# A change to a kernel

A Trainium2 kernel in Tile for eight cores. Each change is traced through the code before it is run; then its result is given, and at the end why.

## The reference

~~~python
import math
import jax
import jax.numpy as jnp
from jax import lax
import numpy as np
D_MODEL = 2048
BATCH = 1
SEQ = 256
DEPTH = 2
N_MIXERS = 2
N_ATTN_LAYERS = (DEPTH + 1) // 2
N_CONV_LAYERS = DEPTH // 2
HEAD_DIM = 128
N_HEADS = D_MODEL // HEAD_DIM
N_KV_HEADS = 4
N_REP = N_HEADS // N_KV_HEADS
IDX_HEADS = 16
IDX_DIM = 64
TOPK_MAX = 256
Q_BLOCK = 128
CONV_WIDTH = 3
FFN_HIDDEN = int(math.ceil(8 * D_MODEL / 3 / 256) * 256)
ROPE_THETA = 10000.0
RMS_EPS = 1e-6
Q_COLS = N_HEADS * HEAD_DIM
KV_COLS = N_KV_HEADS * HEAD_DIM
QI_COLS = IDX_HEADS * IDX_DIM
ATTN_IN_COLS = Q_COLS + 2 * KV_COLS + QI_COLS + IDX_DIM + IDX_HEADS
ATTN_SPLITS = (Q_COLS, Q_COLS + KV_COLS, Q_COLS + 2 * KV_COLS,
               Q_COLS + 2 * KV_COLS + QI_COLS, Q_COLS + 2 * KV_COLS + QI_COLS + IDX_DIM)
kernel_name = "hybrid_dsa_shortconv_swiglu"
def _rmsnorm(x, g):
    xf = x.astype(jnp.float32)
    y = xf * lax.rsqrt(jnp.mean(xf * xf, axis=-1, keepdims=True) + RMS_EPS)
    return (y * g.astype(jnp.float32)).astype(x.dtype)
def _rope_tables(seq_len, dim):
    inv_freq = 1.0 / (ROPE_THETA ** (jnp.arange(0, dim, 2, dtype=jnp.float32) / dim))
    ang = jnp.arange(seq_len, dtype=jnp.float32)[:, None] * inv_freq[None, :]
    return jnp.cos(ang)[None, :, None, :], jnp.sin(ang)[None, :, None, :]
def _rope(x, cos, sin):
    xf = x.astype(jnp.float32)
    x1, x2 = jnp.split(xf, 2, axis=-1)
    out = jnp.concatenate([x1 * cos - x2 * sin, x2 * cos + x1 * sin], axis=-1)
    return out.astype(x.dtype)
def _dsa_mixer(h, w_in, q_norm, k_norm, w_out):
    B, S, _ = h.shape
    proj = h @ w_in
    q, k, v, qi, ki, wi = jnp.split(proj, ATTN_SPLITS, axis=-1)
    q = q.reshape(B, S, N_HEADS, HEAD_DIM)
    k = k.reshape(B, S, N_KV_HEADS, HEAD_DIM)
    v = v.reshape(B, S, N_KV_HEADS, HEAD_DIM)
    qi = qi.reshape(B, S, IDX_HEADS, IDX_DIM)
    ki = ki.reshape(B, S, 1, IDX_DIM)
    cos_h, sin_h = _rope_tables(S, HEAD_DIM)
    cos_i, sin_i = _rope_tables(S, IDX_DIM)
    q = _rope(_rmsnorm(q, q_norm), cos_h, sin_h)
    k = _rope(_rmsnorm(k, k_norm), cos_h, sin_h)
    qi = _rope(qi, cos_i, sin_i)
    ki = _rope(ki, cos_i, sin_i)[:, :, 0, :]
    wi = wi * (IDX_HEADS ** -0.5 * IDX_DIM ** -0.5)
    topk = min(TOPK_MAX, S // 4)
    key_pos = jnp.arange(S)
    batch_idx = jnp.arange(B)[:, None, None]
    scale = HEAD_DIM ** -0.5
    def block(qb):
        start = qb * Q_BLOCK
        tq = start + jnp.arange(Q_BLOCK)
        qi_b = lax.dynamic_slice_in_dim(qi, start, Q_BLOCK, axis=1)
        wi_b = lax.dynamic_slice_in_dim(wi, start, Q_BLOCK, axis=1)
        q_b = lax.dynamic_slice_in_dim(q, start, Q_BLOCK, axis=1)
        rel = jax.nn.relu(jnp.einsum('bqhd,bsd->bqhs', qi_b, ki).astype(jnp.float32))
        idx_score = jnp.einsum('bqhs,bqh->bqs', rel, wi_b.astype(jnp.float32))
        causal = key_pos[None, None, :] <= tq[None, :, None]
        idx_score = jnp.where(causal, idx_score, -jnp.inf)
        _, sel = lax.top_k(idx_score, topk)
        k_sel = k[batch_idx, sel]
        v_sel = v[batch_idx, sel]
        q_g = q_b.reshape(B, Q_BLOCK, N_KV_HEADS, N_REP, HEAD_DIM)
        logits = jnp.einsum('bqgrd,bqkgd->bqgrk', q_g, k_sel).astype(jnp.float32) * scale
        valid = (sel <= tq[None, :, None])[:, :, None, None, :]
        p = jax.nn.softmax(jnp.where(valid, logits, -jnp.inf), axis=-1).astype(v.dtype)
        o = jnp.einsum('bqgrk,bqkgd->bqgrd', p, v_sel)
        return o.reshape(B, Q_BLOCK, N_HEADS * HEAD_DIM)
    o = lax.map(block, jnp.arange(S // Q_BLOCK))
    o = jnp.transpose(o, (1, 0, 2, 3)).reshape(B, S, N_HEADS * HEAD_DIM)
    return o @ w_out
def _shortconv_mixer(h, w_in, conv_w, w_out):
    proj = h @ w_in
    b_gate, c_gate, u = jnp.split(proj, 3, axis=-1)
    z = c_gate * u
    zp = jnp.pad(z, ((0, 0), (CONV_WIDTH - 1, 0), (0, 0)))
    y = conv_w[0] * zp[:, :-2] + conv_w[1] * zp[:, 1:-1] + conv_w[2] * zp[:, 2:]
    return (b_gate * y) @ w_out
def _swiglu(h, w_gate, w_up, w_down):
    return (jax.nn.silu(h @ w_gate) * (h @ w_up)) @ w_down
def setup_float32(seed: int = 0) -> dict:
    key = jax.random.key(0)
    ks = jax.random.split(key, 16)
    f32 = jnp.float32
    def w(k, shape, fan_in):
        return jax.random.normal(k, shape, f32) * (fan_in ** -0.5)
    def gain(k, shape):
        return 1.0 + 0.02 * jax.random.normal(k, shape, f32)
    na, nc = N_ATTN_LAYERS, N_CONV_LAYERS
    return {
        "x": jax.random.normal(ks[0], (BATCH, SEQ, D_MODEL), f32),
        "attn_norm": gain(ks[1], (na, D_MODEL)),
        "attn_w_in": w(ks[2], (na, D_MODEL, ATTN_IN_COLS), D_MODEL),
        "attn_q_norm": gain(ks[3], (na, HEAD_DIM)),
        "attn_k_norm": gain(ks[4], (na, HEAD_DIM)),
        "attn_w_out": w(ks[5], (na, N_HEADS * HEAD_DIM, D_MODEL), N_HEADS * HEAD_DIM),
        "conv_norm": gain(ks[6], (nc, D_MODEL)),
        "conv_w_in": w(ks[7], (nc, D_MODEL, 3 * D_MODEL), D_MODEL),
        "conv_w": w(ks[8], (nc, CONV_WIDTH, D_MODEL), CONV_WIDTH),
        "conv_w_out": w(ks[9], (nc, D_MODEL, D_MODEL), D_MODEL),
        "ffn_norm": gain(ks[10], (DEPTH, D_MODEL)),
        "ffn_w_gate": w(ks[11], (DEPTH, D_MODEL, FFN_HIDDEN), D_MODEL),
        "ffn_w_up": w(ks[12], (DEPTH, D_MODEL, FFN_HIDDEN), D_MODEL),
        "ffn_w_down": w(ks[13], (DEPTH, FFN_HIDDEN, D_MODEL), FFN_HIDDEN),
    }
def reference_float32(x, attn_norm, attn_w_in, attn_q_norm, attn_k_norm, attn_w_out,
              conv_norm, conv_w_in, conv_w, conv_w_out,
              ffn_norm, ffn_w_gate, ffn_w_up, ffn_w_down):
    for i in range(DEPTH):
        j = i // N_MIXERS
        if i % N_MIXERS == 0:
            x = x + _dsa_mixer(_rmsnorm(x, attn_norm[j]), attn_w_in[j], attn_q_norm[j],
                               attn_k_norm[j], attn_w_out[j])
        else:
            x = x + _shortconv_mixer(_rmsnorm(x, conv_norm[j]), conv_w_in[j], conv_w[j], conv_w_out[j])
        x = x + _swiglu(_rmsnorm(x, ffn_norm[i]), ffn_w_gate[i], ffn_w_up[i], ffn_w_down[i])
    return x
_drawn_inputs = setup_float32
def setup_float32(seed=0):
    import zlib
    import numpy as np
    out = dict(_drawn_inputs(seed))
    spreads = {}
    factors = {'attn_q_norm': 8.0, 'attn_k_norm': 8.0, 'conv_norm': 2.828, 'ffn_norm': 3.277}
    for name, (base, spread) in spreads.items():
        noise = np.random.default_rng([zlib.crc32(name.encode()), seed]).standard_normal(out[name].shape)
        drawn = base * np.exp(spread * noise) if base else spread * noise
        out[name] = jnp.asarray(drawn.astype(out[name].dtype))
    for name, factor in factors.items():
        out[name] = (out[name] * factor).astype(out[name].dtype)
    return out
def setup_inputs():
    return {k: jnp.asarray(v).astype(jnp.bfloat16) for k, v in setup_float32(0).items()}
def reference(**inputs):
    out = reference_float32(**{k: v.astype(jnp.float32) for k, v in inputs.items()})
    return jax.tree.map(lambda v: v.astype(jnp.bfloat16), out)
~~~

## The kernel

This version passes the check below.

~~~python
import numpy as np
import concourse.bass as bass
from concourse import mybir
BF = mybir.dt.bfloat16
F32 = mybir.dt.float32
ACT = mybir.ActivationFunctionType
OP = mybir.AluOpType
AX = mybir.AxisListType
G8 = [list(range(8))]
ALL = ("core_a", "core_b", "hbm")
NEG = -1.0e30
EPS = 1e-6
def input_shard_spec():
    return {
        "attn_w_out": (None, None, ALL),
        "conv_w": (None, None, ALL),
        "conv_norm": (None, ALL),
        "conv_w_out": (None, None, ALL),
        "ffn_norm": (None, ALL),
        "ffn_w_gate": (None, None, ALL),
        "ffn_w_up": (None, None, ALL),
        "ffn_w_down": (None, None, ALL),
    }
def _tables():
    def cs(dim):
        inv = 1.0 / (np.float32(10000.0) ** (np.arange(0, dim, 2, dtype=np.float32) / np.float32(dim)))
        ang = np.arange(256, dtype=np.float32)[:, None] * inv[None, :].astype(np.float32)
        return np.cos(ang).astype(np.float32), np.sin(ang).astype(np.float32)
    ch, sh = cs(128)
    ci, si = cs(64)
    tab = np.concatenate([ch, sh, ci, -si, si], axis=1)
    return np.ascontiguousarray(tab.reshape(2, 128, 224).transpose(1, 0, 2)).astype(np.float32)
def kernel(tc, ins, outs):
    nc = tc.nc
    out = outs[0]
    sync = mybir.DependencyInfo(mybir.DependencyClass.Sync, mybir.DependencyReason.DATA)
    pid = nc.sync.partition_id()
    grp = pid // 2
    wdmas = []
    ncoll = [0]
    def coll(outs_, ins_, pattern, kind, inc=16, **kw):
        ncoll[0] += 1
        with tc.collective(replica_groups=G8, shared_outs=[outs_], sems=1, stream=f"c{ncoll[0] % 12}") as cc:
            cc.remote_dma_broadcast_einops(outs_, ins_, remote_sem=cc.sems[0], **{kind: pattern}, **kw)
            cc.wait_inc(cc.sems[0], inc, acquire=[outs_])
    def wload(dst, src, depth=3, slow=False):
        d = nc.sync.dma_start(out=dst, in_=src, allow_slow_non_contiguous=True) if slow else \
            nc.sync.dma_start(out=dst, in_=src)
        if len(wdmas) >= depth:
            tc.add_manual_dep(d.ins, wdmas[-depth].ins.name, sync, reason="throttle")
        wdmas.append(d)
        return d
    with (
        tc.sbuf_pool(name="const", bufs=1) as cp,
        tc.sbuf_pool(name="wts", bufs=1) as wp,
        tc.sbuf_pool(name="act", bufs=1) as ap,
        tc.psum_pool(name="psum", bufs=1) as pp,
        tc.manual_schedule(engines={mybir.EngineType.PE, mybir.EngineType.Activation, mybir.EngineType.DVE}),
    ):
        def ps(tag, bufs, dtype=F32, name=None):
            n = 512 if dtype == F32 else 1024
            return pp.tile([128, n], dtype, tag=tag, bufs=bufs, name=name or tag)
        tab_d = nc.inline_tensor(_tables(), name="ropetab")
        wsel_d = nc.inline_tensor(np.ascontiguousarray(np.broadcast_to(np.eye(16, dtype=np.float32), (128, 16, 16))),
                                  name="headpick")
        idn_d = nc.inline_tensor(np.eye(128, dtype=np.float32), name="identity")
        fill = cp.tile([128, 512], BF, name="fill")
        nc.vector.memset(fill[:], 0.0)
        gains = cp.tile([28, 128], BF, name="gains")
        nc.scalar.dma_start(out=gains[0:16, :], in_=ins["attn_norm"][0].rearrange("(k p) -> k p", p=128))
        ident_b = cp.tile([128, 128], BF, name="ident_b")
        ident_f = cp.tile([128, 128], F32, name="ident_f")
        nc.scalar.dma_start(out=ident_f[:], in_=idn_d[:])
        ones_f = cp.tile([128, 128], F32, name="ones_f")
        nc.vector.memset(ones_f[:], 1.0)
        pfill = pp.tile([128, 512], F32, name="pfill")
        def keep_warm(n, after=None):
            for _ in range(n):
                i = nc.tensor.matmul(pfill[:], lhsT=fill[:, 0:128], rhs=fill[:], start=True, stop=True)
                if after is not None:
                    tc.add_manual_dep(i.ins, after.ins.name, sync, reason="pace")
        keep_warm(8)
        caus_b = cp.tile([128, 128], BF, name="caus_b")
        nc.gpsimd.memset(caus_b[:], 0.0)
        nc.gpsimd.affine_select(out=caus_b[:], in_=caus_b[:], pattern=[[-1, 128]], compare_op=OP.is_ge,
                                fill=NEG, base=0, channel_multiplier=1)
        nc.vector.tensor_copy(ident_b[:], ident_f[:])
        mhalf = cp.tile([128, 3], F32, name="mhalf")
        nc.vector.memset(mhalf[:], -0.5)
        warm = cp.tile([128, 4], F32, name="warm")
        nc.scalar.activation(warm[:, 0:3], mhalf[:], ACT.Exp)
        wsend = cp.tile([128, 2], BF, name="wsend")
        nc.vector.memset(wsend[:], 0.0)
        wrecv = cp.tile([128, 8, 2], BF, name="wrecv")
        coll(wrecv[:], wsend[:], "R p f -> S p R f", "repeat")
        gT = cp.tile([128, 28], F32, name="gT")
        agf = gT[:, 0:16]
        fg = gT[:, 16:20].rearrange("p (l j) -> p l j", l=2)
        cg = gT[:, 20:22]
        cwf = gT[:, 22:28].rearrange("p (w j) -> p w j", w=3)
        m_t = [cp.tile([128, 6, 128], BF, name=f"m{t}") for t in range(2)]
        wo = wp.tile([128, 16, 256], BF, name="wo")
        def gu_tiles(layer, cs=range(8)):
            return ([wp.tile([128, 2, 768], BF, tag="gua", bufs=8, name=f"gua{layer}_{c}") for c in cs],
                    [wp.tile([128, 2, 704], BF, tag="gub", bufs=8, name=f"gub{layer}_{c}") for c in cs])
        def dn_tiles(layer):
            return ([wp.tile([128, 5, 256], BF, tag="dn", bufs=8, name=f"dn{layer}_{r}") for r in range(8)],
                    wp.tile([128, 4, 256], BF, tag="dnx", bufs=1, name=f"dnx{layer}"))
        def load_gu(layer, tiles):
            for half, a, b, u in ((0, 0, 384, 384), (1, 384, 704, 384)):
                for c in range(8):
                    for o, w in ((0, "ffn_w_gate"), (u, "ffn_w_up")):
                        wload(tiles[half][c][:, :, o:o + b - a],
                              ins[w][layer, c * 256:(c + 1) * 256, a:b].rearrange("(k p) f -> p k f", p=128), 4)
        def load_dn(layer, tiles):
            full, rest = tiles
            w = ins["ffn_w_down"][layer]
            for r in range(8):
                d = nc.sync.dma_start(out=rest[16 * r:16 * r + 16],
                                      in_=w[r * 704 + 640:(r + 1) * 704, :].rearrange("(j p) f -> p j f", p=16))
                if r == 0:
                    tc.add_manual_dep(d.ins, wdmas[-4].ins.name, sync, reason="throttle")
            for r in range(8):
                wload(full[r][:], w[r * 704:r * 704 + 640, :].rearrange("(i p) f -> p i f", p=128), 2 + layer)
        xres = ap.tile([128, 2, 256], F32, name="xres")
        def newton_rsqrt(v, n, tagp, pool):
            I32 = mybir.dt.int32
            k = 0.703952253
            y = pool.tile([128, n], F32, tag=tagp + "y", bufs=2, name="nry")
            a = pool.tile([128, n], F32, tag=tagp + "a", bufs=2, name="nra")
            hv = pool.tile([128, n], F32, tag=tagp + "h", bufs=2, name="nrh")
            nc.vector.tensor_scalar(y[:].bitcast(I32), v.bitcast(I32), 1, None, OP.logical_shift_right)
            nc.vector.tensor_scalar(y[:].bitcast(I32), y[:].bitcast(I32), -1.0, float(0x5F1FFFF9), OP.mult, OP.add)
            nc.vector.tensor_scalar(hv[:], v, 0.5 * k * k, None, OP.mult)
            for w, c in ((v, 2.38924456), (hv[:], 1.5)):
                nc.vector.scalar_tensor_tensor(a[:], y[:], y[:, 0:1], w, OP.mult, OP.mult)
                nc.vector.scalar_tensor_tensor(y[:], a[:], c, y[:], OP.subtract, OP.mult)
            return y, k
        def proj_out(w, src, t, mid=None):
            p = ps("mm", 2)
            for j in range(2):
                for kt in range(16):
                    nc.tensor.matmul(p[:, j * 128:(j + 1) * 128], lhsT=w[:, kt, j * 128:(j + 1) * 128],
                                     rhs=src[:, kt // 2, (kt % 2) * 128:(kt % 2) * 128 + 128],
                                     start=(kt == 0), stop=(kt == 15))
                if j == 0 and mid:
                    mid()
            xr = xres[:, :, t * 128:(t + 1) * 128]
            nc.vector.tensor_tensor(xr, p[:, 0:256].rearrange("p (j f) -> p j f", j=2), xr, OP.add)
        def xpre(gain, t):
            xr = xres[:, :, t * 128:(t + 1) * 128]
            msg = ap.tile([128, 258], BF, tag="msg", bufs=2, name="msg")
            sq = ap.tile([128, 2, 128], F32, tag="sq", bufs=1, name="sq")
            nc.scalar.activation(sq[:], xr, ACT.Square)
            for j in range(2):
                nc.vector.tensor_scalar(msg[:, j * 128:(j + 1) * 128], xr[:, j], gain[:, j:j + 1], None, OP.mult)
            return msg, sq
        def xgo(msg, sq):
            p = ps("tp", 2)
            for j in range(2):
                nc.tensor.matmul(p[:, 0:1], lhsT=sq[:, j], rhs=ones_f[:, 0:1], start=(j == 0), stop=(j == 1))
            nc.vector.tensor_copy(msg[:, 256:257], p[:, 0:1])
            nc.vector.tensor_tensor(msg[:, 257:258], p[:, 0:1], msg[:, 256:257], OP.subtract)
            ev = ap.tile([128, 8, 258], BF, tag="xg", bufs=2, name="xg")
            coll(ev[:], msg[:], "R p f -> S p R f", "repeat")
            return ev
        def xstat(ev):
            ss = ap.tile([128, 1], F32, tag="ss", bufs=2, name="ss")
            nc.vector.tensor_reduce(ss[:], ev[:, :, 256:258], AX.XY, OP.add)
            nc.vector.tensor_scalar(ss[:], ss[:], 1.0 / 2048, EPS, OP.mult, OP.add)
            ry, c = newton_rsqrt(ss[:], 1, "nc", ap)
            dg = ap.tile([128, 128], F32, tag="dg", bufs=2, name="dg")
            nc.vector.tensor_scalar(dg[:], ident_f[:], ry[:, 0:1], c, OP.mult, OP.mult)
            return dg
        def xbc(dg):
            pb = ps("tp", 2)
            nc.tensor.matmul(pb[:, 0:128], lhsT=ones_f[:], rhs=dg[:], start=True, stop=True)
            rsb = ap.tile([128, 128], F32, tag="rsb", bufs=2, name="rsb")
            nc.vector.tensor_copy(rsb[:], pb[:, 0:128])
            return rsb
        def mmk(p, w_of, ev):
            for kt in range(16):
                nc.tensor.matmul(p, lhsT=w_of(kt), rhs=ev[:, kt // 2, (kt % 2) * 128:(kt % 2) * 128 + 128],
                                 start=(kt == 0), stop=(kt == 15))
        def hid_mm(gu, ev, i, mid=None):
            p = ps("acc", 3)
            half, c0 = (0, i * 128) if i < 3 else (1, (i - 3) * 128)
            if i < 5:
                for j in range(2):
                    mmk(p[:, j * 128:(j + 1) * 128],
                        lambda kt: gu[half][kt // 2][:, kt % 2, j * 384 + c0:j * 384 + c0 + 128], ev)
                    if j == 0 and mid:
                        mid()
            else:
                mmk(p[:, 0:128], lambda kt: gu[1][kt // 2][:, kt % 2, 256:384], ev)
            return p
        def hid_act(p, rsb, m, i):
            gs = ap.tile([128, 2, 128], F32, tag="gs", bufs=3, name="gs")
            sl = ap.tile([128, 128], F32, tag="sl", bufs=2, name="sl")
            if i < 5:
                rb = rsb[:].unsqueeze(1).broadcast_to([128, 2, 128])
                nc.vector.tensor_tensor(gs[:], p[:, 0:256].rearrange("p (j f) -> p j f", j=2), rb, OP.mult)
                nc.scalar.activation(sl[:], gs[:, 0], ACT.Silu)
                nc.vector.tensor_tensor(m[:, i], sl[:], gs[:, 1], OP.mult)
            else:
                nc.vector.tensor_tensor(gs[:, 0], p[:, 0:128], rsb[:], OP.mult)
                nc.scalar.activation(sl[64:128], gs[0:64, 0], ACT.Silu)
                nc.vector.tensor_tensor(m[64:128, 5], sl[64:128], gs[64:128, 0], OP.mult)
        def tail_cols(gu):
            for c in range(8):
                nc.vector.tensor_copy(gu[1][c][:, :, 320:384], gu[1][c][:, :, 640:704])
        def hid_head(gu, ev, m, dg):
            rsb = []
            h0 = hid_mm(gu, ev, 0)
            h1 = hid_mm(gu, ev, 1, lambda: rsb.append(xbc(dg)))
            hid_act(h0, rsb[0], m, 0)
            hid_act(h1, rsb[0], m, 1)
            return rsb[0]
        oT = [None, None]
        e = [None, None]
        with tc.sbuf_pool(name="attn", bufs=1) as tp:
            xt = [tp.tile([128, 2048], BF, name=f"xt{t}") for t in range(2)]
            xhi = tp.tile([128, 16, 256], BF, name="xhi")
            xlo = tp.tile([128, 16, 256], BF, name="xlo")
            widx = tp.tile([128, 16, 208], BF, name="widx")
            wqkv = tp.tile([128, 16, 512], BF, name="wqkv")
            wi_r = ins["attn_w_in"][0].rearrange("(k p) c -> p k c", p=128)
            for h in range(2):
                for t in range(2):
                    nc.sync.dma_start(out=xt[t][:, h * 1024:(h + 1) * 1024],
                                      in_=ins["x"][0, t * 128:(t + 1) * 128, h * 1024:(h + 1) * 1024])
                kk = slice(8 * h, 8 * h + 8)
                wload(widx[:, kk, 0:128], wi_r[:, kk, bass.ds(pid * 128 + 3072, 128)], 4)
                wload(widx[:, kk, 128:208], wi_r[:, kk, 4096:4176], 4)
            wsel = tp.tile([128, 2, 16], F32, name="wsel")
            wload(wsel[:], wsel_d[:, bass.ds(pid * 2, 2)], 6)
            tabi = tp.tile([128, 2, 96], F32, name="tabi")
            wload(tabi[:], tab_d[:, :, 128:224], 6)
            tabh = tp.tile([128, 2, 128], F32, name="tabh")
            wload(tabh[:], tab_d[:, :, 0:128], 6)
            qkn = tp.tile([128, 2, 128], BF, name="qkn")
            wload(qkn[:, 0], ins["attn_q_norm"][0:1, :].broadcast_to([128, 128]), 6)
            wload(qkn[:, 1], ins["attn_k_norm"][0:1, :].broadcast_to([128, 128]), 6)
            wv_loads = []
            for h in range(4):
                kk = slice(4 * h, 4 * h + 4)
                wload(wqkv[:, kk, 0:256], wi_r[:, kk, bass.ds(pid * 256, 256)], 4)
                wload(wqkv[:, kk, 256:384], wi_r[:, kk, bass.ds(grp * 128 + 2048, 128)], 4)
            for h in range(4):
                kk = slice(4 * h, 4 * h + 4)
                wv_loads.append(wload(wqkv[:, kk, 384:512], wi_r[:, kk, bass.ds(grp * 128 + 2560, 128)], 4))
            xsh = tp.tile([128, 2, 256], BF, name="xsh")
            wload(xsh[:], ins["x"][0][:, bass.ds(pid * 256, 256)].rearrange("(t p) f -> p t f", p=128), 4)
            nc.sync.dma_start(out=gains[16:20, :], in_=ins["ffn_norm"].rearrange("l (j p) -> (l j) p", p=128))
            nc.sync.dma_start(out=gains[20:22, :], in_=ins["conv_norm"][0].rearrange("(j p) -> j p", p=128))
            nc.sync.dma_start(out=gains[22:28, :], in_=ins["conv_w"][0].rearrange("w (j p) -> (w j) p", p=128))
            for h in range(4):
                wload(wo[:, 4 * h:4 * h + 4],
                      ins["attn_w_out"][0, h * 512:(h + 1) * 512].rearrange("(k p) f -> p k f", p=128), 4)
            gu0 = gu_tiles(0)
            dn0 = dn_tiles(0)
            load_gu(0, gu0)
            load_dn(0, dn0)
            causal = tp.tile([128, 2, 256], F32, name="causal")
            nc.gpsimd.memset(causal[:], 0.0)
            for t in range(2):
                nc.gpsimd.affine_select(out=causal[:, t], in_=causal[:, t], pattern=[[-1, 256]], compare_op=OP.is_ge,
                                        fill=NEG, base=t * 128, channel_multiplier=1)
            sel = tp.tile([128, 16], F32, name="sel")
            nc.vector.tensor_reduce(sel[:], ident_f[:].rearrange("q (r p) -> q p r", p=16), AX.X, OP.add)
            pg = ps("acc", 3, BF)
            nc.tensor.transpose(pg[:, 0:16], gains[0:16, :], ident_b[0:16, 0:16])
            nc.vector.tensor_copy(gT[:, 0:16], pg[:, 0:16])
            pidx = [ps("acc", 3, name=f"pidx{t}") for t in range(2)]
            ms = tp.tile([128, 2], F32, name="ms")
            rs = tp.tile([128, 2], F32, name="rs")
            msn = tp.tile([128, 2], F32, name="msn")
            emsn = tp.tile([128, 2], F32, name="emsn")
            rsk = tp.tile([16, 2, 128], F32, name="rsk")
            pows = []
            def stats(t):
                nc.scalar.activation(xt[t][:], xt[t][:], ACT.Square, accum_out=ms[:, t:t + 1])
                nc.vector.tensor_scalar(msn[:, t:t + 1], ms[:, t:t + 1], 1.0 / 2048, EPS, OP.mult, OP.add)
                pows.append(nc.gpsimd.tensor_tensor(rs[:, t:t + 1], msn[:, t:t + 1], mhalf[:, 0:1], OP.pow))
            def stats_diag(t):
                nc.vector.tensor_scalar(emsn[:, t:t + 1], msn[:, t:t + 1], EPS, None, OP.mult)
                dg = ap.tile([128, 128], F32, tag="dg", bufs=2, name="dg")
                nc.vector.tensor_scalar(dg[:], ident_f[:], rs[:, t:t + 1], None, OP.mult)
                return dg
            def stats_row(t, dg):
                pb = ps("tp", 2)
                nc.tensor.matmul(pb[0:16, 0:128], lhsT=ones_f[:, 0:16], rhs=dg[:], start=True, stop=True)
                nc.scalar.copy(rsk[:, t], pb[0:16, 0:128])
            def idx_mm(c, ts=(0, 1)):
                for kt in range(2 * c, 2 * c + 2):
                    for t in ts:
                        for i, xs in enumerate((xhi, xlo)):
                            nc.tensor.matmul(pidx[t][:, 0:208], lhsT=xs[:, kt, t * 128:(t + 1) * 128], rhs=widx[:, kt],
                                             start=(kt == 0 and i == 0), stop=(kt == 15 and i == 1))
            def split_t(c):
                p = ps(("tp", "mm")[c % 2], 2, BF)
                pv = p[:, 0:512].rearrange("p (k t f) -> p k t f", k=2, t=2)
                for k in range(2):
                    kt = c * 2 + k
                    for t in range(2):
                        nc.tensor.transpose(pv[:, k, t], xt[t][:, kt * 128:(kt + 1) * 128], ident_b[:])
                for k in range(2):
                    kt = c * 2 + k
                    nc.scalar.activation(xhi[:, kt], p[:, k * 256:(k + 1) * 256], ACT.Copy, scale=agf[:, kt:kt + 1])
                for k in range(2):
                    kt = c * 2 + k
                    nc.vector.scalar_tensor_tensor(xlo[:, kt], p[:, k * 256:(k + 1) * 256], agf[:, kt:kt + 1], xhi[:, kt],
                                                   OP.mult, OP.subtract)
            for c in range(4):
                split_t(c)
            keep_warm(4)
            idx_mm(0)
            idx_mm(1)
            for c in range(4, 8):
                split_t(c)
            for c in range(2, 6):
                idx_mm(c)
            for t in range(2):
                idx_mm(6, (t,))
                idx_mm(7, (t,))
            qiT = tp.tile([128, 256], F32, name="qiT")
            kiT = tp.tile([128, 256], F32, name="kiT")
            pqkv = [ps("acc", 3, name=f"pqkv{t}") for t in range(2)]
            qT = tp.tile([128, 2, 256], F32, name="qT")
            kT = tp.tile([128, 256], F32, name="kT")
            vv = tp.tile([128, 2, 128], BF, name="vv")
            wio, sc, rl, sca = [], [], [], []
            for t in range(2):
                n = 128 * (t + 1)
                wio.append(tp.tile([128, 2], F32, name=f"wio{t}"))
                sc.append(tp.tile([128, n], F32, name=f"sc{t}"))
                rl.append(tp.tile([128, 2, n], F32, name=f"rl{t}"))
                sca.append(tp.tile([128, n], F32, name=f"sca{t}"))
            def qk_mm(t, k0, k1):
                for kt in range(k0, k1):
                    for xs in (xhi, xlo):
                        nc.tensor.matmul(pqkv[t][:, 0:384], lhsT=xs[:, kt, t * 128:(t + 1) * 128], rhs=wqkv[:, kt, 0:384],
                                         start=(kt == 0 and xs is xhi), stop=(kt == 15 and xs is xlo))
            def v_mm(t):
                pv = ps("tp", 2)
                for kt in range(16):
                    nc.tensor.matmul(pv[:, 0:128], lhsT=xhi[:, kt, t * 128:(t + 1) * 128], rhs=wqkv[:, kt, 384:512],
                                     start=(kt == 0), stop=(kt == 15))
                nc.scalar.activation(vv[:, t], pv[:, 0:128], ACT.Copy, scale=rs[:, t:t + 1])
            def idx_rope(t):
                ri = tp.tile([128, 3, 64], F32, tag="ri", bufs=2, name="ri")
                r2 = tp.tile([128, 3, 64], F32, tag="r2", bufs=2, name="r2")
                pv = pidx[t][:, 0:192].rearrange("p (h f) -> p h f", h=3)
                cosb = tabi[:, t, 0:32].unsqueeze(1).broadcast_to([128, 6, 32])
                nc.vector.tensor_tensor(ri[:].rearrange("p h (a f) -> p (h a) f", a=2),
                                        pidx[t][:, 0:192].rearrange("p (h f) -> p h f", f=32), cosb, OP.mult)
                nsin = tabi[:, t, 32:64].unsqueeze(1).broadcast_to([128, 3, 32])
                psin = tabi[:, t, 64:96].unsqueeze(1).broadcast_to([128, 3, 32])
                nc.vector.tensor_tensor(r2[:, :, 0:32], pv[:, :, 32:64], nsin, OP.mult)
                nc.vector.tensor_tensor(r2[:, :, 32:64], pv[:, :, 0:32], psin, OP.mult)
                nc.vector.tensor_tensor(ri[:], ri[:], r2[:], OP.add)
                rk = tp.tile([128, 2, 64], F32, tag="rk", bufs=2, name="rk")
                nc.vector.tensor_copy(rk[:], ri[:, 2:3].broadcast_to([128, 2, 64]))
                wj = tp.tile([128, 2, 16], F32, tag="wj", bufs=2, name="wj")
                nc.vector.tensor_tensor(wj[:], pidx[t][:, 192:208].unsqueeze(1).broadcast_to([128, 2, 16]), wsel[:], OP.mult)
                nc.vector.tensor_reduce(wio[t][:], wj[:], AX.X, OP.add)
                return ri, rk
            def idx_tr(t, ri, rk):
                pt, pk = ps("mm", 2), ps("tp", 2)
                nc.tensor.transpose(pk[:, 0:128], rk[:].rearrange("p h f -> p (h f)"), ident_f[:])
                nc.tensor.transpose(pt[:, 0:128], ri[:, 0:2].rearrange("p h f -> p (h f)"), ident_f[:])
                nc.scalar.copy(kiT[:, t * 128:(t + 1) * 128], pk[:, 0:128])
                nc.scalar.copy(qiT[:, t * 128:(t + 1) * 128], pt[:, 0:128])
            def idx_scores(t):
                n = 128 * (t + 1)
                for h in range(2):
                    pscr = ps(("tp", "mm")[h], 2)
                    nc.tensor.matmul(pscr[:, 0:n], lhsT=qiT[64 * h:64 * h + 64, t * 128:(t + 1) * 128],
                                     rhs=kiT[64 * h:64 * h + 64, 0:n], start=True, stop=True)
                    nc.scalar.activation(rl[t][:, h], pscr[:, 0:n], ACT.Relu)
                nc.vector.scalar_tensor_tensor(sc[t][:], rl[t][:, 0], wio[t][:, 0:1], causal[:, t, 0:n], OP.mult, OP.add)
                i = nc.vector.scalar_tensor_tensor(sc[t][:], rl[t][:, 1], wio[t][:, 1:2], sc[t][:], OP.mult, OP.add)
                if t == 0:
                    tc.add_manual_dep(wv_loads[0].ins, i.ins.name, sync, reason="exchange first")
                coll(sca[t][:], sc[t][:], "R (S p) f -> S (R p) f", "rearrange")
            reds = [tp.tile([16, 128 * (t + 1)], F32, name=f"red{t}") for t in range(2)]
            def topk_mm(t):
                n = 128 * (t + 1)
                prs = ps("mm", 2)
                nc.tensor.matmul(prs[0:16, 0:n], lhsT=sel[:], rhs=sca[t][:], start=True, stop=True)
                return prs
            def topk_red(t, prs):
                n = 128 * (t + 1)
                nc.vector.tensor_tensor(reds[t][:], prs[0:16, 0:n], rsk[:, 0:t + 1].rearrange("p a f -> p (a f)"), OP.mult)
            def topk(t):
                n = 128 * (t + 1)
                red = reds[t]
                for r in range(8):
                    src = red[:]
                    m8 = tp.tile([16, 8], F32, tag="m8", bufs=2, name="m8")
                    nc.vector.max(m8[:], src)
                    mr = nc.vector.match_replace(red[:], m8[:], src, -3.0e38)
                    yield
                mloc = tp.tile([16, n], BF, name=f"mloc{t}")
                nc.vector.tensor_scalar(mloc[:], red[:], -2.0e38, NEG, OP.is_gt, OP.mult)
                mall = tp.tile([128, n], BF, name=f"mall{t}")
                coll(mall[:], mloc[:], "R p f -> S (R p) f", "repeat")
                masks[t] = mall
                yield
            masks = [None, None]
            plvs = [None, None]
            def rope(t):
                n = 128 * (t + 1)
                pq = pqkv[t]
                qss = tp.tile([128, 3], F32, tag="qss", bufs=2, name="qss")
                jq = tp.tile([128, 3, 128], F32, tag="jq", bufs=1, name="jq")
                for h in range(3):
                    nc.scalar.activation(jq[:, h], pq[:, h * 128:(h + 1) * 128], ACT.Square, accum_out=qss[:, h:h + 1])
                yield
                rstd = tp.tile([128, 3], F32, tag="rstd", bufs=2, name="rstd")
                nc.vector.tensor_scalar(qss[:], qss[:], 1.0 / 128, emsn[:, t:t + 1], OP.mult, OP.add)
                nc.gpsimd.tensor_tensor(rstd[:], qss[:], mhalf[:], OP.pow)
                rq = tp.tile([128, 3, 2, 64], F32, tag="rq", bufs=2, name="rq")
                r2 = tp.tile([128, 3, 2, 64], F32, tag="rq2", bufs=1, name="rq2")
                pv = pq[:, 0:384].rearrange("p (h a f) -> p h a f", h=3, a=2)
                nc.vector.tensor_tensor(rq[:], pv, gt[:, t, :, 0:2], OP.mult)
                yield
                nc.vector.tensor_tensor(r2[:, :, 0], pv[:, :, 1], gt[:, t, :, 2], OP.mult)
                nc.vector.tensor_tensor(r2[:, :, 1], pv[:, :, 0], gt[:, t, :, 3], OP.mult)
                yield
                nc.vector.tensor_tensor(rq[:], rq[:], r2[:], OP.add)
                rqs = tp.tile([128, 3, 128], F32, tag="rqs", bufs=2, name="rqs")
                for h in range(3):
                    nc.scalar.activation(rqs[:, h], rq[:, h].rearrange("p a f -> p (a f)"), ACT.Copy, scale=rstd[:, h:h + 1])
                yield
                pt = ps("mm", 2)
                for h in range(3):
                    nc.tensor.transpose(pt[:, h * 128:(h + 1) * 128], rqs[:, h], ident_f[:])
                nc.scalar.copy(kT[:, t * 128:(t + 1) * 128], pt[:, 256:384])
                nc.scalar.copy(qT[:, :, t * 128:(t + 1) * 128], pt[:, 0:256].rearrange("p (h f) -> p h f", h=2))
                yield
                pl = ps("acc", 3)
                plv = pl[:].rearrange("p (h f) -> p h f", h=2)
                for h in range(2):
                    nc.tensor.matmul(plv[:, h, 0:n], lhsT=qT[:, h, t * 128:(t + 1) * 128], rhs=kT[:, 0:n],
                                     start=(h == 0), stop=False, skip_group_check=True)
                    nc.tensor.matmul(plv[:, h, t * 128:n], lhsT=ident_b[:], rhs=caus_b[:], start=False, stop=False,
                                     skip_group_check=True)
                plvs[t] = plv
                yield
            def softmax(t):
                n = 128 * (t + 1)
                plv = plvs[t]
                for h in range(2):
                    nc.tensor.matmul(plv[:, h, 0:n], lhsT=ident_b[:], rhs=masks[t][:], start=False, stop=(h == 1),
                                     skip_group_check=True)
                nmx = tp.tile([128, 6], F32, tag="nmx", bufs=2, name="nmx")
                nc.vector.tensor_reduce(nmx[:, 0:2], plv[:, :, 0:n], AX.X, OP.max, negate=True)
                pe = tp.tile([128, 2, 256], BF, tag="pe", bufs=2, name="pe")
                for h in range(2):
                    nc.scalar.activation(pe[:, h, 0:n], plv[:, h, 0:n], ACT.Exp, bias=nmx[:, h:h + 1],
                                         accum_out=nmx[:, 2 + h:3 + h])
                yield
                nc.vector.reciprocal(nmx[:, 4:6], nmx[:, 2:4])
                pT = tp.tile([128, t + 1, 2, 128], BF, name=f"pT{t}")
                p = ps("tp", 2, BF)
                pb = tp.tile([128, 2, 256], BF, tag="pb", bufs=2, name="pb")
                for h in range(2):
                    nc.vector.tensor_scalar(pb[:, h, 0:n], pe[:, h, 0:n], nmx[:, 4 + h:5 + h], None, OP.mult)
                    for k in range(t + 1):
                        nc.tensor.transpose(p[:, (2 * k + h) * 128:(2 * k + h + 1) * 128], pb[:, h, k * 128:(k + 1) * 128],
                                            ident_b[:])
                nc.scalar.copy(pT[:].rearrange("p k h f -> p (k h f)"), p[:, 0:2 * n])
                yield
                po = ps("mm", 2)
                for k in range(t + 1):
                    nc.tensor.matmul(po[:, 0:256], lhsT=vv[:, k], rhs=pT[:, k].rearrange("p h f -> p (h f)"),
                                     start=(k == 0), stop=(k == t))
                om = ap.tile([128, 256], BF, tag="om", bufs=2, name="om")
                nc.scalar.copy(om[:], po[:, 0:256])
                ev = ap.tile([128, 8, 256], BF, tag="og", bufs=2, name="og")
                coll(ev[:], om[:], "R p f -> S p R f", "repeat")
                oT[t] = ev
                yield
            stats(0)
            qkx = tp.tile([128, 2, 2, 128], F32, name="qkx")
            for g, sg in ((0, 1.0), (1, -1.0)):
                for a, f in ((0, float(128 ** -0.5)), (1, 1.0)):
                    nc.scalar.activation(qkx[:, g, a], qkn[:, a], ACT.Copy, scale=sg * f)
            gt = tp.tile([128, 2, 3, 4, 64], F32, name="gt")
            def rope_tables(t):
                for h, a in ((0, 0), (1, 0), (2, 1)):
                    cos, sin = tabh[:, t, 0:64], tabh[:, t, 64:128]
                    nc.gpsimd.tensor_tensor(gt[:, t, h, 0:2], cos.unsqueeze(1).broadcast_to([128, 2, 64]),
                                            qkx[:, 0, a].rearrange("p (c f) -> p c f", c=2), OP.mult)
                    nc.gpsimd.tensor_tensor(gt[:, t, h, 2], sin, qkx[:, 1, a, 64:128], OP.mult)
                    nc.gpsimd.tensor_tensor(gt[:, t, h, 3], sin, qkx[:, 0, a, 0:64], OP.mult)
            rope_tables(0)
            keep_warm(2)
            rr0 = idx_rope(0)
            idx_tr(0, *rr0)
            rr1 = idx_rope(1)
            qk_mm(0, 0, 1)
            idx_scores(0)
            dg0 = stats_diag(0)
            qk_mm(0, 1, 2)
            idx_tr(1, *rr1)
            qk_mm(0, 2, 4)
            idx_scores(1)
            stats_row(0, dg0)
            stats(1)
            rope_tables(1)
            qk_mm(0, 4, 7)
            topk_red(0, topk_mm(0))
            k0, k1 = topk(0), topk(1)
            r0, r1 = rope(0), rope(1)
            s0, s1 = softmax(0), softmax(1)
            qk_mm(0, 7, 16)
            next(k0), next(k0), next(k0)
            dg1 = stats_diag(1)
            next(k0)
            next(r0)
            stats_row(1, dg1)
            prs1 = topk_mm(1)
            next(k0), next(k0)
            next(r0), next(k0), next(r0), next(k0), next(k0)
            v_mm(0)
            pg2 = ps("mm", 2, BF)
            nc.tensor.transpose(pg2[:, 0:28], gains[:, :], ident_b[0:28, 0:28])
            nc.scalar.copy(gT[:, 16:28], pg2[:, 16:28])
            for j in range(2):
                p = ps("tp", 2, BF)
                for t in range(2):
                    nc.tensor.transpose(p[:, t * 128:(t + 1) * 128], xsh[:, t, j * 128:(j + 1) * 128], ident_b[:])
                nc.scalar.copy(xres[:, j], p[:, 0:256])
            next(r0)
            topk_red(1, prs1)
            next(k1)
            qk_mm(1, 0, 6)
            next(r0)
            qk_mm(1, 6, 8)
            next(r0)
            next(k1)
            next(s0)
            next(k1)
            qk_mm(1, 8, 12)
            next(s0)
            qk_mm(1, 12, 13)
            next(s0)
            qk_mm(1, 13, 16)
            next(r1)
            next(k1), next(k1), next(k1), next(k1)
            next(r1), next(r1), next(r1)
            next(k1), next(k1)
            v_mm(1)
            keep_warm(5)
            proj_out(wo, oT[0], 0)
            xm = xpre(fg[:, 0], 0)
            next(r1)
            e[0] = xgo(*xm)
            next(r1)
            next(s1)
            keep_warm(4)
            h0 = hid_mm(gu0, e[0], 0, lambda: next(s1))
            dga = xstat(e[0])
            rsb = []
            next(s1)
            h1 = hid_mm(gu0, e[0], 1, lambda: rsb.append(xbc(dga)))
            rsba = rsb[0]
            hid_act(h0, rsba, m_t[0], 0)
            hid_act(h1, rsba, m_t[0], 1)
        with tc.sbuf_pool(name="tail", bufs=1, reuse_waits="tile") as qp:
            def send5(m):
                g = qp.tile([128, 4, 128], BF, tag="mg5", bufs=2, name="mg5")
                coll(g[:], m[64:128, 5], "R (j p) f -> S (R p) j f", "repeat", sizes={"j": 4})
                return g
            def sendm(m, a, b):
                g = qp.tile([128, 8, b - a, 128], BF, tag=f"mg{a}", bufs=2, name=f"mg{a}")
                coll(g[:], m[:, a:b], "R p i f -> S p R i f", "repeat")
                return g
            def ktiles(dn, g5, ga, gb):
                full, rest = dn
                for g, i0, n in ((ga, 0, 3), (None, 0, 0), (gb, 3, 2)):
                    if g is None:
                        for j in range(4):
                            yield rest[:, j], g5[:, j]
                    for i in range(n):
                        for r in range(8):
                            yield full[r][:, i0 + i], g[:, r, i]
            def down(dn, g, t):
                p = ps("mm", 2)
                for i, (w, h) in enumerate(ktiles(dn, *g)):
                    for j in range(2):
                        nc.tensor.matmul(p[:, j * 128:(j + 1) * 128], lhsT=w[:, j * 128:(j + 1) * 128], rhs=h,
                                         start=(i == 0 and j == 0), stop=(i == 43 and j == 1), skip_group_check=True)
                xr = xres[:, :, t * 128:(t + 1) * 128]
                nc.vector.tensor_tensor(xr, p[:, 0:256].rearrange("p (j f) -> p j f", j=2), xr, OP.add)
            def down_tok(dn, g, a, b):
                p = ps("mm", 2)
                for i, (w, h) in enumerate(ktiles(dn, *g)):
                    nc.tensor.matmul(p[:, 0:b - a], lhsT=h, rhs=w[:, a:b], start=(i == 0), stop=(i == 43))
                return p
            def hid(gu, ev, rsb, m, i):
                hid_act(hid_mm(gu, ev, i), rsb, m, i)
            ci = [qp.tile([128, 4, 3, 256], BF, name=f"ci{c}") for c in range(4)]
            ci_r = ins["conv_w_in"][0].rearrange("(k p) c -> p k c", p=128)
            for c in range(4):
                for j in range(3):
                    wload(ci[c][:, :, j], ci_r[:, 4 * c:4 * c + 4, bass.ds(pid * 256 + 2048 * j, 256)])
            co = qp.tile([128, 16, 256], BF, name="co")
            for h in range(2):
                wload(co[:, 8 * h:8 * h + 8],
                      ins["conv_w_out"][0, h * 1024:(h + 1) * 1024].rearrange("(k p) f -> p k f", p=128))
            gr = gu_tiles(1, range(4, 8))
            gu1 = ([qp.tile([128, 2, 768], BF, name=f"gua1_{c}") for c in range(4)] + gr[0],
                   [qp.tile([128, 2, 704], BF, name=f"gub1_{c}") for c in range(4)] + gr[1])
            load_gu(1, gu1)
            dn1 = dn_tiles(1)
            load_dn(1, dn1)
            z = qp.tile([128, 2, 258], F32, name="z")
            nc.gpsimd.memset(z[:, :, 0:2], 0.0)
            ma, mb = m_t
            hid(gu0, e[0], rsba, ma, 2)
            gaa = sendm(ma, 0, 3)
            tail_cols(gu0)
            proj_out(wo, oT[1], 1)
            x = xpre(fg[:, 0], 1)
            h = hid_mm(gu0, e[0], 3)
            e[1] = xgo(*x)
            hid_act(h, rsba, ma, 3)
            hid(gu0, e[0], rsba, ma, 5)
            g5a = send5(ma)
            h = hid_mm(gu0, e[0], 4)
            dgb = xstat(e[1])
            hid_act(h, rsba, ma, 4)
            gba = sendm(ma, 3, 5)
            rsbb = hid_head(gu0, e[1], mb, dgb)
            hid(gu0, e[1], rsbb, mb, 2)
            gab = sendm(mb, 0, 3)
            down(dn0, (g5a, gaa, gba), 0)
            x = xpre(cg, 0)
            h = hid_mm(gu0, e[1], 5)
            e[0] = xgo(*x)
            hid_act(h, rsbb, mb, 5)
            g5b = send5(mb)
            hid(gu0, e[1], rsbb, mb, 3)
            h = hid_mm(gu0, e[1], 4)
            dga = xstat(e[0])
            hid_act(h, rsbb, mb, 4)
            gbb = sendm(mb, 3, 5)
            bys = [None, None]
            def conv_cu(ev, t, j, mid=None):
                p = ps("acc", 3)
                for a in range(2):
                    mmk(p[:, a * 128:(a + 1) * 128],
                        lambda kt: ci[kt // 4][:, kt % 4, 1 + a, j * 128:(j + 1) * 128], ev)
                    if a == 0 and mid:
                        mid()
                return p
            def conv_z(p, rsb, t, j):
                rb = rsb[:].unsqueeze(1).broadcast_to([128, 2, 128])
                cu = ap.tile([128, 2, 128], F32, tag="gs", bufs=3, name="cu")
                nc.vector.tensor_tensor(cu[:], p[:, 0:256].rearrange("p (j f) -> p j f", j=2), rb, OP.mult)
                nc.vector.tensor_tensor(z[:, j, 2 + t * 128:2 + (t + 1) * 128], cu[:, 0], cu[:, 1], OP.mult)
            def conv_y(y, t, j):
                zz = z[:, j, t * 128:t * 128 + 130]
                nc.vector.tensor_scalar(y[:, j], zz[:, 0:128], cwf[:, 0, j:j + 1], None, OP.mult)
                nc.vector.scalar_tensor_tensor(y[:, j], zz[:, 1:129], cwf[:, 1, j:j + 1], y[:, j], OP.mult, OP.add)
                nc.vector.scalar_tensor_tensor(y[:, j], zz[:, 2:130], cwf[:, 2, j:j + 1], y[:, j], OP.mult, OP.add)
            def conv(ev, t, dg, late=False, mid=None):
                y = qp.tile([128, 2, 128], F32, tag="y", bufs=2, name="y")
                p0 = conv_cu(ev, t, 0)
                rs_ = []
                if not late:
                    rs_.append(xbc(dg))
                p1 = conv_cu(ev, t, 1, (lambda: rs_.append(xbc(dg))) if late else None)
                rsb = rs_[0]
                conv_z(p0, rsb, t, 0)
                conv_y(y, t, 0)
                conv_z(p1, rsb, t, 1)
                conv_y(y, t, 1)
                p = ps("acc", 3)
                for j in range(2):
                    mmk(p[:, j * 128:(j + 1) * 128], lambda kt: ci[kt // 4][:, kt % 4, 0, j * 128:(j + 1) * 128], ev)
                if mid:
                    mid()
                rb = rsb[:].unsqueeze(1).broadcast_to([128, 2, 128])
                bb = ap.tile([128, 2, 128], F32, tag="gs", bufs=3, name="bb")
                nc.vector.tensor_tensor(bb[:], p[:, 0:256].rearrange("p (j f) -> p j f", j=2), rb, OP.mult)
                by = ap.tile([128, 256], BF, tag="om", bufs=2, name="by")
                nc.vector.tensor_tensor(by[:].rearrange("p (j f) -> p j f", j=2), bb[:], y[:], OP.mult)
                bg = ap.tile([128, 8, 256], BF, tag="og", bufs=2, name="bg")
                coll(bg[:], by[:], "R p f -> S p R f", "repeat")
                return bg
            xtok = [None, None]
            def tok(t):
                p = ps("tp", 2)
                for j in range(2):
                    nc.tensor.transpose(p[:, j * 128:(j + 1) * 128], xres[:, j, t * 128:(t + 1) * 128], ident_f[:])
                xtok[t] = qp.tile([128, 256], F32, name=f"xk{t}")
                nc.scalar.copy(xtok[t][:], p[:, 0:256])
            bys[0] = conv(e[0], 0, dga)
            down(dn0, (g5b, gab, gbb), 1)
            x1 = xpre(cg, 1)
            def go1():
                e[1] = xgo(*x1)
            proj_out(co, bys[0], 0, go1)
            x = xpre(fg[:, 1], 0)
            keep_warm(3)
            e[0] = xgo(*x)
            dgb = xstat(e[1])
            dgs = []
            bys[1] = conv(e[1], 1, dgb, True, lambda: dgs.append(xstat(e[0])))
            dga = dgs[0]
            def store(p, t, a, b):
                fm = ap.tile([128, 256], BF, tag="om", bufs=2, name="fm")
                nc.vector.tensor_tensor(fm[:, a:b], p[:, 0:b - a], xtok[t][:, a:b], OP.add)
                fo = qp.tile([128, 8, b - a], BF, tag=f"fo{a}{b}", bufs=1, name="fo")
                coll(fo[:], fm[:, a:b], "R p f -> S p R f", "repeat")
                nc.scalar.dma_start(out=out[0, t * 128:(t + 1) * 128, :].rearrange("p (r f) -> p r f", r=8)[:, :, a:b],
                                    in_=fo[:])
            rsba = hid_head(gu1, e[0], ma, dga)
            hid(gu1, e[0], rsba, ma, 2)
            gaa = sendm(ma, 0, 3)
            proj_out(co, bys[1], 1)
            x = xpre(fg[:, 1], 1)
            tail_cols(gu1)
            h = hid_mm(gu1, e[0], 3)
            e[1] = xgo(*x)
            hid_act(h, rsba, ma, 3)
            hid(gu1, e[0], rsba, ma, 5)
            g5a = send5(ma)
            tok(0)
            tok(1)
            h = hid_mm(gu1, e[0], 4)
            dgb = xstat(e[1])
            hid_act(h, rsba, ma, 4)
            gba = sendm(ma, 3, 5)
            rsbb = hid_head(gu1, e[1], mb, dgb)
            hid(gu1, e[1], rsbb, mb, 2)
            gab = sendm(mb, 0, 3)
            hid(gu1, e[1], rsbb, mb, 5)
            g5b = send5(mb)
            hid(gu1, e[1], rsbb, mb, 3)
            hid(gu1, e[1], rsbb, mb, 4)
            gbb = sendm(mb, 3, 5)
            store(down_tok(dn1, (g5a, gaa, gba), 0, 256), 0, 0, 256)
            for a in (0, 128):
                store(down_tok(dn1, (g5b, gab, gbb), a, a + 128), 1, a, a + 128)
~~~

## The check

Each version is built for the chip and then run in the instruction-level simulator with its race detector on. The run must end, and the outputs must be finite and agree with the reference within bounds. A version can fail by a data race, a semaphore race, a deadlock, NaN or inf, wrong values, a read of memory that it has not written, or a refusal by the build. The simulator fills memory that was never written with NaN and refuses most reads of bytes that still belong to an earlier tile. Tile gives a tile its slot at its first write; tiles of one tag take their slots in the order in which the code first writes them, while other ready work may be reordered; a deadlock over slots is found when the kernel is built.

## Change 1, to the kernel above

~~~diff
--- before.py
+++ after.py
@@ -73,6 +73,8 @@
         nc.scalar.dma_start(out=ident_f[:], in_=idn_d[:])
         ones_f = cp.tile([128, 128], F32, name="ones_f")
         nc.vector.memset(ones_f[:], 1.0)
+        ones_b = cp.tile([128, 1], BF, name="ones_b")
+        nc.vector.memset(ones_b[:], 1.0)
         pfill = pp.tile([128, 512], F32, name="pfill")
         def keep_warm(n, after=None):
             for _ in range(n):
@@ -149,24 +151,23 @@
             nc.vector.tensor_tensor(xr, p[:, 0:256].rearrange("p (j f) -> p j f", j=2), xr, OP.add)
         def xpre(gain, t):
             xr = xres[:, :, t * 128:(t + 1) * 128]
-            msg = ap.tile([128, 258], BF, tag="msg", bufs=2, name="msg")
-            sq = ap.tile([128, 2, 128], F32, tag="sq", bufs=1, name="sq")
+            msg = ap.tile([128, 129], F32, tag="msg", bufs=2, name="msg")
+            sq = ap.tile([128, 2, 128], BF, tag="sq", bufs=1, name="sq")
             nc.scalar.activation(sq[:], xr, ACT.Square)
             for j in range(2):
-                nc.vector.tensor_scalar(msg[:, j * 128:(j + 1) * 128], xr[:, j], gain[:, j:j + 1], None, OP.mult)
+                nc.vector.tensor_scalar(msg[:].bitcast(BF)[:, j * 128:(j + 1) * 128], xr[:, j], gain[:, j:j + 1], None, OP.mult)
             return msg, sq
         def xgo(msg, sq):
             p = ps("tp", 2)
             for j in range(2):
-                nc.tensor.matmul(p[:, 0:1], lhsT=sq[:, j], rhs=ones_f[:, 0:1], start=(j == 0), stop=(j == 1))
-            nc.vector.tensor_copy(msg[:, 256:257], p[:, 0:1])
-            nc.vector.tensor_tensor(msg[:, 257:258], p[:, 0:1], msg[:, 256:257], OP.subtract)
-            ev = ap.tile([128, 8, 258], BF, tag="xg", bufs=2, name="xg")
+                nc.tensor.matmul(p[:, 0:1], lhsT=sq[:, j], rhs=ones_b[:], start=(j == 0), stop=(j == 1))
+            nc.vector.tensor_copy(msg[:, 128:129], p[:, 0:1])
+            ev = ap.tile([128, 8, 129], F32, tag="xg", bufs=2, name="xg")
             coll(ev[:], msg[:], "R p f -> S p R f", "repeat")
-            return ev
+            return ev[:].bitcast(BF)
         def xstat(ev):
             ss = ap.tile([128, 1], F32, tag="ss", bufs=2, name="ss")
-            nc.vector.tensor_reduce(ss[:], ev[:, :, 256:258], AX.XY, OP.add)
+            nc.vector.tensor_reduce(ss[:], ev.bitcast(F32)[:, :, 128:129], AX.XY, OP.add)
             nc.vector.tensor_scalar(ss[:], ss[:], 1.0 / 2048, EPS, OP.mult, OP.add)
             ry, c = newton_rsqrt(ss[:], 1, "nc", ap)
             dg = ap.tile([128, 128], F32, tag="dg", bufs=2, name="dg")
~~~

### Trace

1. The diff, hunk by hunk.
 - Hunk 1 adds `ones_b`, a [128, 1] BF tile in the const pool, with a DVE memset to 1.0.
 - Hunk 2, `xpre`: `msg` goes from [128, 258] BF to [128, 129] F32 (tag "msg", bufs 2). `sq` goes from F32 to BF. The DVE gain products are written through `msg[:].bitcast(BF)`.
 - Hunk 2, `xgo`: the matmul takes `sq` (BF) and `ones_b` (BF). The copy/subtract pair becomes one copy into `msg[:, 128:129]`. `xg` becomes [128, 8, 129] F32, and the return value is `ev[:].bitcast(BF)`, an access pattern rather than a tile.
 - Hunk 2, `xstat`: reduces `ev.bitcast(F32)[:, :, 128:129]` over XY.

2. `ones_b`: who writes it before the first read? `nc.vector.memset(ones_b[:], 1.0)` stands on the DVE stream near the top, far before the first `xgo`. 1.0 is exact in bf16. The reader is PE, a tracked cross-engine dependency. The new memset's DVE neighbours are the `ones_f` memset and the `ident_b` copy, which touch other tiles. The tile adds 2 bytes of data per partition plus padding. `sq` shrinks from 1024 to 512 bytes, so net space does not grow.

3. `msg` bytes. The old row is 258 × 2 = 516 bytes; the new row is 129 × 4 = 516. Bitcast to BF it has 258 columns. j = 0 writes columns 0:128 (bytes 0 to 255), j = 1 writes 128:256 (bytes 256 to 511). `msg[:, 128:129]` is bytes 512 to 515. Together all 516 bytes are written before the broadcast, with no overlap. Bytes 512 to 515 start on a multiple of 4, as the Trainium skill's SBUF page requires of a 4-byte operand.

4. Does `msg[:].bitcast(BF)` work on a full access pattern with a size change? The kernel uses `y[:].bitcast(I32)` at equal size only. Here 129 F32 become 258 BF in the last dimension, which is contiguous with step 1, so widening the last count is well defined. For `ev[:].bitcast(BF)` the shape [128, 8, 129] becomes [128, 8, 258], with the middle step 129 becoming 258. Nothing printed shows the binding rejecting this; the implementation is not printed.

5. The users of the returned pattern. `mmk` does `ev[:, kt // 2, (kt % 2) * 128:(kt % 2) * 128 + 128]`.
 - kt = 0: rank 0, columns 0:128.
 - kt = 7: rank 3, columns 128:256.
 - kt = 15: rank 7, columns 128:256.
 All lie below 258, and the values are the bf16 products, byte for byte as before. The rhs is [128, 128] bf16 with unit step; rank r starts at byte 516r, a multiple of 2. `conv_cu` and `conv` pass `ev` to `mmk` the same way. `proj_out` indexes `src` from `oT` and `bys`, which come from the untouched "og" tiles. No user applies `ev[:]` in full to the returned value, and slicing an access pattern is used elsewhere (`xr[:, j]`).

6. `xstat`: `ev.bitcast(F32)` takes [128, 8, 258] BF back to [128, 8, 129] F32, and column 128 is byte 512 of each rank's row. The reduced pattern is [128, 8, 1]. AX.XY over dimensions 8 and 1 sums eight partial sums to a [128, 1] output. F32 in and out, so no low-precision accumulation check arises. Does a count of 1 with step 129 matter? It remains a valid strided pattern of eight elements, bytes 512, 1028, ..., 4124, all multiples of 4.

7. The matmul of squares. `lhsT=sq[:, j]` is [128, 128] BF and rhs [128, 1] BF: both bf16, so no mixed operands. The output is F32 PSUM `p[:, 0:1]`, K = 128, M = 128, N = 1. j = 0 has start, j = 1 has stop, within one bank. The accumulation stays fp32.

8. Precision: does rounding the squares to bf16 leave wrong values? Each square carries a relative error up to 2^-9, about 0.002, independent in sign. The sum of 2048 nonnegative terms averages these to roughly 0.001 / sqrt(2048) times a small factor, about 5e-5 relative. The rsqrt halves it. That is far below bf16 output rounding. The previous split into a bf16 high part and a bf16 remainder had about 2^-17 error; the new transfer is exact fp32. These norms come after the top-k selection, which uses `stats` from `xt`, so no selection depends on them. The suspicion closes on magnitude.

9. The collective. `coll(ev[:], msg[:], "R p f -> S p R f", "repeat")` has F32 on both sides, 129 elements per partition and rank, 516 bytes as before. `shared_outs=[outs_]` and `acquire=[outs_]` both name `ev[:]`, so the receive buffer is the same tile and the same access. No cast occurs, and the semaphore increment (16) and the stream counter are unchanged. Is a dtype-dependent limit possible? The score exchange already sends F32 `sc[t]` into F32 `sca[t]`, though with "rearrange".

10. Dependency tracking through the bitcast. The reader names a BF view of tile `ev`; the writer is the collective on the F32 view. Would the tracker miss the overlap? `newton_rsqrt` writes `y[:].bitcast(I32)` and then reads `y[:]` as F32, and its correctness rests on tracking by tile and bytes. The bitcast keeps the tensor, and an access pattern holds tensor, offset and steps. For `msg`, the DVE writes through the BF view and the remote DMA reads the F32 view; the last DVE write, the copy to column 128, comes later in DVE order and is itself named in F32.

11. Slots. "xg" bufs 2: writes go e[0] t0, e[1], e[0] conv, e[1] conv, e[0] layer 1, e[1]. The third write waits for readers of the first. The last reader of the first e[0] is `h = hid_mm(gu0, e[0], 4)`, issued before the `xgo` of `cg, 0`. The Python value `e[0]` keeps only the pattern, yet release depends on accessors, not on the variable. "msg" rotates as before, and "sq" with bufs 1 is still read by the matmul pair before the next ACT Square.

12. Engine legality. DVE writes bf16 to SBUF, ACT writes bf16 `sq` to SBUF, DVE reads PSUM `p[:, 0:1]` as F32 and writes F32 SBUF. One DVE instruction (the subtract) is gone; it carried no wait others needed, since the copy still reads `p` and releases the bank.

13. Weighing: no ordering, space or index fault appears. The riskiest new access is the F32 reduce through a twice-bitcast pattern. It closes on `ev = ap.tile([128, 8, 129], F32, ...)`, whose column 128 holds bytes 512 to 515, written by `nc.vector.tensor_copy(msg[:, 128:129], p[:, 0:1])` and sent whole. The forecast is a pass, with small doubt left on the size-changing bitcast.

Verdict before the run: it passes the check (chance of passing: 88 in 100).

### Result

The version passed the check.

## Why change 1 passed

A near version produced NaN or inf:

~~~text
concourse.bass_interp.WorkerFailure: Worker process crashed during simulation: 7 (exit code 1), 8 (exit code 1)
Worker 7 raised bass_rust.NonfiniteError: msg_847 has 1 nan elements, 0.0030281007751937986%
(The other workers' errors are in this exception's `raised`, and on stderr.)
~~~

From that version to this one:

~~~diff
--- before.py
+++ after.py
@@ -152,9 +152,9 @@
         def xpre(gain, t):
             xr = xres[:, :, t * 128:(t + 1) * 128]
-            msg = ap.tile([128, 258], BF, tag="msg", bufs=2, name="msg")
+            msg = ap.tile([128, 129], F32, tag="msg", bufs=2, name="msg")
             sq = ap.tile([128, 2, 128], BF, tag="sq", bufs=1, name="sq")
             nc.scalar.activation(sq[:], xr, ACT.Square)
             for j in range(2):
-                nc.vector.tensor_scalar(msg[:, j * 128:(j + 1) * 128], xr[:, j], gain[:, j:j + 1], None, OP.mult)
+                nc.vector.tensor_scalar(msg[:].bitcast(BF)[:, j * 128:(j + 1) * 128], xr[:, j], gain[:, j:j + 1], None, OP.mult)
             return msg, sq
         def xgo(msg, sq):
@@ -162,11 +162,11 @@
             for j in range(2):
                 nc.tensor.matmul(p[:, 0:1], lhsT=sq[:, j], rhs=ones_b[:], start=(j == 0), stop=(j == 1))
-            nc.vector.tensor_copy(msg[:, 256:258].bitcast(F32), p[:, 0:1])
-            ev = ap.tile([128, 8, 258], BF, tag="xg", bufs=2, name="xg")
+            nc.vector.tensor_copy(msg[:, 128:129], p[:, 0:1])
+            ev = ap.tile([128, 8, 129], F32, tag="xg", bufs=2, name="xg")
             coll(ev[:], msg[:], "R p f -> S p R f", "repeat")
-            return ev
+            return ev[:].bitcast(BF)
         def xstat(ev):
             ss = ap.tile([128, 1], F32, tag="ss", bufs=2, name="ss")
-            nc.vector.tensor_reduce(ss[:], ev[:].bitcast(F32)[:, :, 128:129], AX.XY, OP.add)
+            nc.vector.tensor_reduce(ss[:], ev.bitcast(F32)[:, :, 128:129], AX.XY, OP.add)
             nc.vector.tensor_scalar(ss[:], ss[:], 1.0 / 2048, EPS, OP.mult, OP.add)
             ry, c = newton_rsqrt(ss[:], 1, "nc", ap)
~~~

The easiest place to break is the fp32 sum that travels in the same row as bf16 products. The near version kept `msg` as a [128, 258] BF tile and wrote the sum through `msg[:, 256:258].bitcast(F32)`, so column 256 is the low half of an fp32 word read as bf16. Those are low mantissa bits, and a pattern with all eight exponent bits set and a nonzero fraction reads as NaN although the sum is finite.

The message fits: `msg_847 has 1 nan elements, 0.0030281007751937986%` is one of 128 × 258 = 33024 bf16 elements. It names no instruction; the broadcast's read of `msg[:]` as BF is the likely place.

The version here declares `msg = ap.tile([128, 129], F32, ...)` and sends `ev[:]` and `msg[:]` as F32, so the sum is judged as one finite word. The converse view is safe too: two packed bf16 products read as fp32 take their exponent from the upper, finite bf16. The BF view returned by `xgo` is read only in columns 0:256 by `mmk`, and `xstat` goes back to F32 for column 128. That the near version's row was judged as bf16 comes from the message's element count.

On a chip. No chip run of this version is shown, and a pass in the simulator leaves that open.

The trace in hindsight. Steps 3, 5 and 6 decided it: the byte layout holds and each reader takes its bytes in the right dtype. The trace never asked whether raw fp32 halves could read as NaN, the risk the near run shows; its named closing line covers that only by accident.

Step 8 is false: "relative error up to 2^-9, about 0.002". bf16 keeps 8 significant bits, so rounding errs up to 2^-8, about 0.004. The averaged effect stays far below output rounding.

The pass settles the doubt of step 4 about the size-changing bitcast, of step 9 about dtype and of step 10 about tracking, for the simulator. Step 4 rested on unprinted code.

To carry over. When one message packs fp32 words beside bf16 data, check under which dtype each copy and broadcast views every byte: an fp32 word's low half can read as a bf16 NaN, while two finite bf16 values viewed as one fp32 stay finite.
